# A change to a kernel

A Trainium2 kernel in raw Bass. Each change is traced through the code before it is run; then its result is given, and at the end why.

## The inputs

From the reference program:

~~~python
D_MODEL = 1024
BATCH = 1
SEQ = 1024
DEPTH = 1
HEAD_DIM = 64
N_Q_HEADS = 8
N_KV_HEADS = 2
GROUP = N_Q_HEADS // N_KV_HEADS
ATTN_WIDTH = N_Q_HEADS * HEAD_DIM
KV_WIDTH = N_KV_HEADS * HEAD_DIM
WINDOW = 128
BLOCK = 128
ROPE_THETA = 10000.0
LRU_WIDTH = D_MODEL // 2
LRU_HEADS = 8
LRU_BLOCK = LRU_WIDTH // LRU_HEADS
LRU_C = 8.0
CONV_WIDTH = 4
N_EXPERTS = 32
TOP_K = 4
D_EXPERT = D_MODEL
SWIGLU_LIMIT = 7.0
SWIGLU_ALPHA = 1.702
MOE_CHUNK = 128
NORM_EPS = 1e-6
NEG_INF = -1e30
IN_SPLITS = (ATTN_WIDTH, KV_WIDTH, KV_WIDTH, LRU_WIDTH, LRU_WIDTH, D_MODEL, D_MODEL)
IN_WIDTH = sum(IN_SPLITS)
kernel_name = "hybrid_swa_sink_rglru_moe_block"
_drawn_inputs = setup_inputs
def setup_inputs(seed: int = 0) -> dict:
    key = jax.random.key(seed)
    ks = jax.random.split(key, 24)
    f32 = jnp.float32
    nrm = lambda k, shape, scale: jax.random.normal(k, shape, f32) * scale
    a0 = jax.random.uniform(ks[9], (DEPTH, LRU_WIDTH), f32, 0.9, 0.999)
    s0 = a0 ** (1.0 / LRU_C)
    lru_lambda = jnp.log(s0) - jnp.log1p(-s0)
    return {
        "x": nrm(ks[0], (BATCH, SEQ, D_MODEL), 1.0),
        "positions": jnp.broadcast_to(jnp.arange(SEQ, dtype=jnp.int32), (BATCH, SEQ)),
        "norm_mix_g": 1.0 + nrm(ks[1], (DEPTH, D_MODEL), 0.02),
        "w_in": nrm(ks[2], (DEPTH, D_MODEL, IN_WIDTH), D_MODEL ** -0.5),
        "conv_w": nrm(ks[3], (DEPTH, CONV_WIDTH, LRU_WIDTH), CONV_WIDTH ** -0.5),
        "conv_b": nrm(ks[4], (DEPTH, LRU_WIDTH), 0.01),
        "w_rg": nrm(ks[5], (DEPTH, LRU_HEADS, LRU_BLOCK, LRU_BLOCK), LRU_BLOCK ** -0.5),
        "b_rg": nrm(ks[6], (DEPTH, LRU_WIDTH), 0.01),
        "w_ig": nrm(ks[7], (DEPTH, LRU_HEADS, LRU_BLOCK, LRU_BLOCK), LRU_BLOCK ** -0.5),
        "b_ig": nrm(ks[8], (DEPTH, LRU_WIDTH), 0.01),
        "lru_lambda": lru_lambda,
        "attn_sinks": nrm(ks[10], (DEPTH, N_Q_HEADS), 0.5),
        "w_attn_o": nrm(ks[11], (DEPTH, ATTN_WIDTH, D_MODEL), ATTN_WIDTH ** -0.5),
        "w_lru_o": nrm(ks[12], (DEPTH, LRU_WIDTH, D_MODEL), LRU_WIDTH ** -0.5),
        "w_out": nrm(ks[13], (DEPTH, D_MODEL, D_MODEL), D_MODEL ** -0.5),
        "norm_ffn_g": 1.0 + nrm(ks[14], (DEPTH, D_MODEL), 0.02),
        "w_router": nrm(ks[15], (DEPTH, D_MODEL, N_EXPERTS), D_MODEL ** -0.5),
        "b_router": nrm(ks[16], (DEPTH, N_EXPERTS), 0.01),
        "w_gate_up": nrm(ks[17], (DEPTH, N_EXPERTS, D_MODEL, 2 * D_EXPERT), D_MODEL ** -0.5),
        "b_gate_up": nrm(ks[18], (DEPTH, N_EXPERTS, 2 * D_EXPERT), 0.01),
        "w_down": nrm(ks[19], (DEPTH, N_EXPERTS, D_EXPERT, D_MODEL), D_EXPERT ** -0.5),
        "b_down": nrm(ks[20], (DEPTH, N_EXPERTS, D_MODEL), 0.01),
        "norm_final_g": 1.0 + nrm(ks[21], (D_MODEL,), 0.02),
    }
def setup_inputs(seed=0):
    import zlib
    import numpy as np
    out = dict(_drawn_inputs(seed))
    spreads = {}
    factors = {'b_rg': 22.093,
     'b_ig': 7.015,
     'attn_sinks': 8.0,
     'b_gate_up': 8.0,
     'b_down': 8.0,
     'norm_final_g': 7.556}
    for name, (base, spread) in spreads.items():
        noise = np.random.default_rng([zlib.crc32(name.encode()), seed]).standard_normal(out[name].shape)
        drawn = base * np.exp(spread * noise) if base else spread * noise
        out[name] = __import__('jax').numpy.asarray(drawn.astype(out[name].dtype))
    for name, factor in factors.items():
        out[name] = (out[name] * factor).astype(out[name].dtype)
    return out
~~~

## The kernel

This version passes the check below. Parts that the changes do not touch are left out, as marked.

~~~python
import concourse.bass as bass
from concourse import mybir
from contextlib import ExitStack
import math
SEQ, D = 1024, 1024
P = 128
NT = SEQ // P
KD = D // P
HALF = 512
N_Q, N_KV, HD = 8, 2, 64
GROUP = N_Q // N_KV
QW, KVW, LW = N_Q * HD, N_KV * HD, D // 2
LM = LW // P
CONV = 4
NE, TOPK = 32, 4
# ... lines 16 to 22 left out
UNIT = KD * HALF
# ... lines 24 to 29 left out
OBUF = 3
BRANCH = [("x", m, th) for th in range(2) for m in range(LM)]
for q, m in enumerate((0, 2)):
    BRANCH += [("y", q, 0)] + [(g, m_, th) for m_ in (m, m + 1) for g in ("r", "i") for th in range(2)]
# ... lines 34 to 44 left out
def hybrid_decoder_block(nc, x, positions, norm_mix_g, w_in, conv_w, conv_b, w_rg, b_rg, w_ig, b_ig,
# ... lines 46 to 66 left out
    with ctx:
# ... lines 68 to 83 left out
        region_s = sb("region_s", [P, LM * SEQ])
# ... lines 85 to 88 left out
        w_hi = over("w_hi", [P, NBUF, 2 * HALF], at_ring, 2 * UNIT)
        w_lo = over("w_lo", [P, NBUF, 2 * HALF], at_ring, 3 * UNIT)
# ... lines 91 to 98 left out
        hT_hi, hT_lo = f32r_view("hT_hi", 4, [KD, SEQ]), f32r_view("hT_lo", 6, [KD, SEQ])
# ... lines 100 to 109 left out
        g_sb = [unit_view(half_slot(2 + b), KD) for b in range(2)]
        g_lo = [f32r_view(f"g_lo{b}", 1 + 0.5 * b, [KD, 2 * P]) for b in range(2)]
# ... lines 112 to 127 left out
        wu = [unit_view(p_, KD) for p_ in place]
# ... lines 129 to 147 left out
        sgate = [[take(HALF) for _ in range(2)] for _ in range(2)]
# ... lines 149 to 152 left out
        g_hi = [over(f"g_hi{n}", [P, 2 * P], at_m, 7 * SEQ + n * 2 * P)[:] for n in range(2)]
        o_hi, o_lo = pieces("o_hi", OBUF, HALF), pieces("o_lo", OBUF, HALF)
        ow_hi = pieces("ow_hi", 2 * GROUP, P)
# ... lines 156 to 168 left out
        gsig = [take(HALF) for _ in range(2)]
        act_rows = [take(HALF) for _ in range(2)]
        glu = take(HALF)
# ... lines 172 to 200 left out
        gmix = sb("gmix", [P, KD])
# ... lines 202 to 216 left out
        psum = ctx.enter_context(nc.psum_tensor("psum", [P, 8 * HALF], f32))
        def bank(n, count=1):
            return psum[:, n * HALF:(n + count) * HALF]
# ... lines 220 to 227 left out
        gates_in = [sem(f"gates_in{j}") for j in range(2)]
# ... lines 229 to 233 left out
        qkv_mm, rope_done, v_done, qkT_mm, qkT_done = (
            sem(n) for n in ("qkv_mm", "rope_done", "v_done", "qkT_mm", "qkT_done"))
        score_mm, score_read, negm_done, exp_done, prob_done = (
            sem(n) for n in ("score_mm", "score_read", "negm_done", "exp_done", "prob_done"))
        pT_mm, pT_done, pv_mm, oT_done = (sem(n) for n in ("pT_mm", "pT_done", "pv_mm", "oT_done"))
        gate_mm, sgate_done, merged_done = (sem(n) for n in ("gate_mm", "sgate_done", "merged_done"))
        gate_hi, gate_lo, o_hi_done, o_lo_done, ow_hi_done, o_mm = (
            sem(n) for n in ("gate_hi", "gate_lo", "o_hi_done", "o_lo_done", "ow_hi_done", "o_mm"))
# ... lines 242 to 275 left out
        def _(sp):
            def tiles(lo, hi):
                for t in range(lo, hi):
# ... lines 279 to 302 left out
            def gates(j):
                for q, off in enumerate((OFF_GA, OFF_GL)):
                    sp.dma_start(g_sb[j % 2][:, :, q * P:(q + 1) * P], w_in_v[:, :, off + P * j:off + P * (j + 1)]).then_inc(gates_in[j % 2], 16)
# ... lines 306 to 309 left out
            sp.wait_ge(qkv_mm, NT)
# ... lines 311 to 313 left out
            for j in range(2, KD):
                sp.wait_ge(gate_mm, KD * (j - 1))
                gates(j)
            sp.wait_ge(gate_mm, KD * KD - KD // 2)
            sp.dma_start(wo_sb[0], w_out_v[:, :, 0:HALF]).then_inc(wo_in[0], 16)
            sp.wait_ge(gate_mm, KD * KD)
            sp.dma_start(wo_sb[1], w_out_v[:, :, HALF:D]).then_inc(wo_in[1], 16)
            sp.wait_ge(o_mm, 16 * KD)
            def unit(i, e):
                col = (0, D, HALF, D + HALF, 0, HALF)[i]
                src = wgu_v if i < 4 else wdn_v
                s_ = src[:, e, :, col:col + HALF] if isinstance(e, int) else (
                    src[:, ds(e, 1), :, col:col + HALF].rearrange("p a k n -> p (a k) n"))
# ... lines 327 to 363 left out
        def _(pe):
            mm = nc.tensor.matmul
# ... lines 366 to 374 left out
            def three(dst, w_hi_, w_lo_, m_hi_, m_lo_, first, final):
                mm(dst, w_hi_, m_hi_, start=first, stop=False)
                mm(dst, w_hi_, m_lo_, start=False, stop=False)
                return mm(dst, w_lo_, m_hi_, start=False, stop=final)
            def branch(n):
                kind, m, th = BRANCH[n]
                if n >= 4:
                    pe.wait_ge(branch_out, n - 3)
                cols, toks = slice(m * P, (m + 1) * P), slice(th * HALF, (th + 1) * HALF)
                if kind in ("r", "i"):
                    if kind == "r" and th == 0:
                        pe.wait_ge(conv_done, m + 1)
                    mm(bank(4 + n % 4), bd[:, "ri".index(kind), m, :], xc[:, m, toks], start=True, stop=True).then_inc(branch_mm, 1)
                    return
                hi, lo = {"x": (wxr_hi, wxr_lo), "y": (wyr_hi, wyr_lo)}[kind]
                if kind == "x" and m == 0:
                    pe.wait_ge(hT_lo_done, 4 * (th + 1))
                for k in range(KD):
                    if m == 0 and th == 0:
                        pe.wait_ge(in_lo_done, IN_ORDER.index(kind) * KD + k + 1)
                    last = three(bank(4 + n % 4), hi[:, k, cols], lo[:, k, cols], hT_hi[:, k, toks], hT_lo[:, k, toks],
# ... lines 396 to 406 left out
            def project(b):
# ... lines 408 to 410 left out
                if b >= 3:
                    pe.wait_ge(oT_done, 2 * (b - 2))
                toks = slice(b * P, (b + 1) * P)
                for k in range(KD):
                    if b == 0:
                        pe.wait_ge(in_lo_done, 2 * KD + k + 1)
                    h_, l_ = hT_hi[:, k, toks], hT_lo[:, k, toks]
                    three(bank(1)[:, 0:2 * KVW], h_, l_, wkv_hi[:, k, :], wkv_lo[:, k, :], k == 0, k == KD - 1)
                for k in range(KD):
                    if b == 0:
                        pe.wait_ge(in_lo_done, 3 * KD + k + 1)
                    h_, l_ = hT_hi[:, k, toks], hT_lo[:, k, toks]
                    wide = [w[:, k, :].rearrange("p (g h d) -> p h g d", g=N_KV, h=GROUP) for w in (wq_hi, wq_lo)]
                    last = three(bank(0), h_, l_, wide[0], wide[1], k == 0, k == KD - 1)
                last.then_inc(qkv_mm, 1)
            def turn_qk(b):
                pe.wait_ge(rope_done, b + 1)
                if b == 0:
                    pe.wait_ge(branch_out, 32)
                if b >= 2:
                    pe.wait_ge(pT_done, 2 * (b - 1))
                for h in range(GROUP):
                    tr(bank(6)[:, h * P:(h + 1) * P], qk[:, 2 * h:2 * h + 2, :], ident[:])
                tr(bank(7)[:, 0:P], qk[:, N_Q:N_Q + 2, :], ident[:]).then_inc(qkT_mm, 1)
            def scores(b, g):
                pe.wait_ge(qkT_done, 2 * (b + 1))
                if b >= 1:
                    pe.wait_ge(score_read, 2 * (b - 1) + g + 1)
                for h in range(GROUP):
                    dst, q_ = bank(2 + 2 * g, 2)[:, h * 2 * P:(h + 1) * 2 * P], qT[64 * g:64 * g + 64, h, :]
                    if b % 4 < 3:
                        last = mm(dst, q_, kT[64 * g:64 * g + 64, b % 4 * P:(b % 4 + 2) * P], start=True, stop=True)
                    else:
                        mm(dst[:, 0:P], q_, kT[64 * g:64 * g + 64, 3 * P:4 * P], start=True, stop=True)
                        last = mm(dst[:, P:2 * P], q_, kT[64 * g:64 * g + 64, 0:P], start=True, stop=True)
                last.then_inc(score_mm, 1)
            def turn_prob(b, g):
                pe.wait_ge(prob_done, 2 * b + g + 1)
                if g == 0 and b + 1 < NT:
                    pe.wait_ge(qkT_done, 2 * (b + 2))
                if 2 * b + g >= 1:
                    pe.wait_ge(pT_done, 2 * b + g)
                for kb in range(2):
                    for h in range(GROUP):
                        last = tr(bank(6 + kb)[:, h * P:(h + 1) * P], prob[g][:, h, kb * P:(kb + 1) * P], ident[:])
                last.then_inc(pT_mm, 1)
            def values(b, g):
                pe.wait_ge(pT_done, 2 * b + g + 1)
                if b + 2 < NT:
                    pe.wait_ge(rope_done, b + 3)
                    pe.wait_ge(v_done, b + 3)
                if b >= 1:
                    pe.wait_ge(oT_done, 2 * (b - 1) + g + 1)
                for kb in range(2):
# ... lines 465 to 470 stand in the diff
                if s < NT:
# ... lines 472 to 505 stand in the diff
                    pe.wait_ge(merged_done, 2 * j)
                for k in range(GROUP):
                    for q in range(2):
                        r = (j * GROUP + k) * 2 + q
                        lo = (wao_lo, wlo_lo)[q][:, k, j * P:(j + 1) * P]
# ... lines 511 to 517 stand in the diff
            def router_T(t):
                pe.wait_ge(h2_done, t + 1)
                if t >= 1:
                    pe.wait_ge(h2T_done, t)
                for k in range(KD):
                    last = tr(bank(4, 2)[:, k * P:(k + 1) * P], h2[t % 2][:, k * P:(k + 1) * P], ident[:])
                last.then_inc(h2T_mm, 1)
            def router_mm(t):
                pe.wait_ge(h2T_done, t + 1)
                if t >= 1:
                    pe.wait_ge(logit_done, t)
                for k in range(KD):
                    last = mm(bank(6)[:, 0:NE], h2T[:, k * P:(k + 1) * P], wrt[:, k, :],
                              start=(k == 0), stop=(k == KD - 1))
                last.then_inc(logit_mm, 1)
            def rank(t):
                pe.wait_ge(mask_done, t + 1)
                if t >= 1:
                    pe.wait_ge(rank_read, t)
                for s in range(t + 1):
                    last = mm(bank(7)[:, 0:NE], (tri_b if s == t else ones_b)[:], mask_b[:, s, :],
                              start=(s == 0), stop=(s == t))
                last.then_inc(rank_mm, 1)
            for t in range(NT + 3):
                if t < NT:
                    if t >= 2:
                        pe.wait_ge(x2_done, t - 1)
                    pe.wait_ge(m_lo_done, t + 1)
                    for half in range(2):
                        for k in range(KD):
                            if t == 0 and k % 2 == 0:
                                pe.wait_ge(wo_lo_done, half * 4 + k // 2 + 1)
                            left = m_lo[:, k, t * P:(t + 1) * P]
                            right = slice(k * HALF, (k + 1) * HALF)
                            acc = bank(2 * (t % 2) + half)
                            mm(acc, m_hi[t % 2][:, k, :], wo_hi[half][:, right], start=(k == 0), stop=False)
                            mm(acc, left, wo_hi[half][:, right], start=False, stop=False)
                            last = mm(acc, m_hi[t % 2][:, k, :], wo_lo[half][:, right], start=False, stop=(k == KD - 1))
                    last.then_inc(wo_mm, 1)
                if 2 <= t < NT + 2:
                    router_mm(t - 2)
                if 1 <= t <= NT:
                    router_T(t - 1)
                if t >= 3:
                    rank(t - 3)
            for s in range(NT):
                last = mm(bank(1)[:, 0:NE], ones_b[:], mask_b[:, s, :], start=(s == 0), stop=(s == NT - 1))
# ... lines 565 to 583 left out
            BIAS_COL = (0, D, HALF, D + HALF, 2 * D, 2 * D + HALF)
            with pe.Fori(0, MAXS // 2) as pair:
                for u in range(2):
                    j = pair * 2 + u
                    with pe.If(j < total):
                        _, _, tail, before, more, _, _ = load_step(pe, j)
                        def bias(dst, i, c, width, rows):
                            return mm(dst, sel_cur[0:96, u, 0:rows], bias3[0:96, BIAS_COL[i] + c:BIAS_COL[i] + c + width],
                                      start=False, stop=True)
                        def piece(n):
                            i, k0 = sub_unit(n)
                            buf = n % NBUF
                            hi, lo = (rows_hi, rows_lo) if i < 4 else (act_hi, act_lo)
                            pe.wait_ge(hi_done, j * SUBS + n + 1)
                            for q in range(2):
                                ks = slice((k0 + q) * P, (k0 + q + 1) * P)
                                wh = w_hi[:, buf, q * HALF:(q + 1) * HALF]
                                mm(bank(i), hi[:, ks], wh, start=(k0 + q == 0), stop=False)
                                mm(bank(i), lo[:, ks], wh, start=False, stop=False)
                            pe.wait_ge(lo_done, j * SUBS + n + 1)
                            for q in range(2):
                                last = mm(bank(i), hi[:, (k0 + q) * P:(k0 + q + 1) * P], w_lo[:, buf, q * HALF:(q + 1) * HALF],
                                          start=False, stop=False)
                            last.then_inc(sub_mm, 1)
                            if k0 + 2 == KD:
                                if i == 0:
                                    pe.wait_ge(sel_ready, j + 1)
                                bias(bank(i), i, 0, HALF, P).then_inc(unit_mm[i], 1)
                        def tail_product(dst, units, stat_of):
                            for k in range(KD):
                                for q in range(QUART):
                                    i, c = units[q // 2], QC * (q % 2)
                                    mm(dst[TAIL * q:TAIL * (q + 1), :], stat_of(k), wu[i][:, k, c:c + QC], start=(k == 0), stop=False)
# ... lines 617 to 662 left out
        def _(act):
            with nc.allow_non_contiguous_dma("small vectors, one element per partition"):
                act.dma_start(gmix[:], norm_mix_g[0].rearrange("(k p) -> p k", p=P)).then_inc(gmix_in, 16)
            act.wait_ge(eps_built, 1)
            def square(t):
# ... lines 668 to 670 left out
                act.activation(rms[:, 0, t:t + 1], ssq[:, 0, t:t + 1], ACT.Sqrt, bias=eps[:], scale=1.0 / D).then_inc(rms_done, 1)
            def hT_high(t):
                act.wait_ge(xT_done, t + 1)
                act.activation(hT_hi[:, :, t * P:(t + 1) * P], bank(2 * (t % 2), 2).rearrange("p (k n) -> p k n", k=KD),
                               ACT.Copy).then_inc(hT_hi_done, 1)
            def in_high(dst, src, arrived):
                act.wait_ge(arrived, 16)
                for k in range(KD):
                    act.activation(dst[:, k, :], src[:, k, :], ACT.Copy, scale=gmix[:, k:k + 1]).then_inc(in_hi_done, 1)
            def branch_copy(n):
                kind, m, th = BRANCH[n]
                act.wait_ge(branch_mm, n + 1)
                if kind in ("r", "i"):
                    dst = xr[:, m, 3 + th * HALF:3 + (th + 1) * HALF] if kind == "r" else igate[:, m, th * HALF:(th + 1) * HALF]
                    act.activation(dst, bank(4 + n % 4), ACT.Sigmoid, bias=(brg if kind == "r" else big)[:, m:m + 1]).then_inc(branch_out, 1)
                else:
                    dst = xr[:, m, 3 + th * HALF:3 + (th + 1) * HALF] if kind == "x" else lruT[:, m, th * HALF:(th + 1) * HALF]
                    act.activation(dst, bank(4 + n % 4), ACT.Copy).then_inc(branch_out, 1)
            for t in range(NT // 2):
                square(t)
                if t >= 1:
                    hT_high(t - 1)
            hT_high(NT // 2 - 1)
            act.wait_ge(gmix_in, 16)
            in_high(wxr_hi, wxr_sb, wxr_in)
            for t in range(NT // 2, NT):
                square(t)
                hT_high(t)
            for n in range(4):
                branch_copy(n)
            in_high(wyr_hi, wyr_sb, wyr_in)
            for n in range(4, 8):
                branch_copy(n)
            act.wait_ge(clam_exp, 1)
            act.activation(clam[:, 1, :], clam[:, 0, :], ACT.Exp, scale=-1.0).then_inc(clam_exp, 1)
            for n in range(8, 26):
                branch_copy(n)
            def decay(m):
                act.wait_ge(ix_done, m + 1)
                act.activation(xc[:, m, :], xr[:, m, 3:3 + SEQ], ACT.Exp, scale=clam[:, 5, m:m + 1]).then_inc(expa_done, 1)
                act.wait_ge(expa_done, 2 * m + 1)
                act.activation(xr[:, m, 3:3 + SEQ], xr[:, m, 3:3 + SEQ], ACT.Tanh, scale=clam[:, 5, m:m + 1]).then_inc(expa_done, 1)
            act.wait_ge(clam_done, 1)
            decay(0)
            decay(1)
            branch_copy(26)
            decay(2)
            decay(3)
            branch_copy(27)
            for m in range(LM):
                act.wait_ge(om_done, m + 1)
                act.activation(xr[:, m, 3:3 + SEQ], xr[:, m, 3:3 + SEQ], ACT.Sqrt, scale=-1.0).then_inc(sqrt_done, 1)
            branch_copy(28)
            act.wait_ge(sin_in, 1)
            act.activation(sin, sin, ACT.Sin).then_inc(sin_done, 1)
            act.activation(cos, cos, ACT.Sin).then_inc(sin_done, 1)
            branch_copy(29)
            in_high(wkv_hi, wkv_sb, wkv_in)
            branch_copy(30)
            branch_copy(31)
            in_high(wq_hi, wq_sb, wq_in)
# ... lines 732 to 737 stand in the diff
                    act.wait_ge(qkT_mm, b + 1)
                    if b >= 1:
                        act.wait_ge(score_mm, 2 * b)
                    act.activation(qT, bank(6), ACT.Copy).then_inc(qkT_done, 1)
                    act.activation(kT[:, (b + 1) % 4 * P:((b + 1) % 4 + 1) * P], bank(7)[:, 0:P], ACT.Copy).then_inc(qkT_done, 1)
                if s >= 2:
                    b = s - 2
# ... lines 745 to 754 stand in the diff
                                       ACT.Copy).then_inc(oT_done, 1)
                if 1 <= s <= NT:
                    b = s - 1
                    for g in range(N_KV):
                        act.wait_ge(negm_done, 2 * b + g + 1)
                        for h in range(GROUP):
                            gh = GROUP * g + h
                            act.activation(prob[g][:, h, :], prob[g][:, h, :], ACT.Exp, bias=negm[:, gh:gh + 1],
                                           accum_out=sume[:, gh:gh + 1])
                        act.activation(esink[:, GROUP * g:GROUP * (g + 1)], esink[:, GROUP * g:GROUP * (g + 1)],
                                       ACT.Exp).then_inc(exp_done, 1)
# ... lines 766 to 778 stand in the diff
                    act.wait_ge((wao_in, wlo_in)[q], (32, 16)[q])
                if r >= 8:
                    act.wait_ge(o_mm, 2 * (r - 8) + 2)
                act.activation(ow_hi[r % 8], (wao_sb, wlo_sb)[q][:, k, j * P:(j + 1) * P], ACT.Copy).then_inc(ow_hi_done, 1)
            def out_high(p_):
                r, th = p_ // 2, p_ % 2
                k, q = r // 2 % 4, r % 2
# ... lines 786 to 796 stand in the diff
                for p_ in range(16 * j, 16 * j + OBUF):
                    out_high(p_)
                act.wait_ge(gate_mm, KD * (j + 1))
                if j >= 1:
# ... lines 801 to 807 stand in the diff
                        gate_high((j + 1) * KD + 1)
                    out_high(p_)
            def h2T_out(t):
                act.wait_ge(h2T_mm, t + 1)
                if t >= 1:
                    act.wait_ge(logit_mm, t)
                act.activation(h2T, bank(4, 2), ACT.Copy).then_inc(h2T_done, 1)
            def wo_high(q):
                half = q // 4
                if q % 4 == 0:
                    act.wait_ge(wo_in[half], 16)
                    act.wait_ge(gate_mm, (KD * KD - KD // 2, KD * KD)[half])
                cols = slice((q % 4) * D, (q % 4 + 1) * D)
                act.activation(wo_hi[half][:, cols], wo_sb[half].rearrange("p k n -> p (k n)")[:, cols],
                               ACT.Copy).then_inc(wo_hi_done, 1)
            def merged_high(t):
                if t % 4 == 0:
                    act.wait_ge(merged_done, 2 * KD - 1 + t // 4)
                if t >= 2:
                    act.wait_ge(wo_mm, t - 1)
                act.activation(m_hi[t % 2][:], merged[:, :, t * P:(t + 1) * P], ACT.Copy).then_inc(m_hi_done, 1)
            def gate_exp(t):
                act.wait_ge(gexp_in, t + 1)
                act.activation(gate4[:, t, :], gate4[:, t, :], ACT.Exp, accum_out=gsum[:, t:t + 1]).then_inc(gexp_done, 1)
            wo_high(0)
            wo_high(1)
            merged_high(0)
            for q in range(2, 8):
                wo_high(q)
            merged_high(1)
            for t in range(NT):
                act.wait_ge(x2_done, t + 1)
                if t >= 2:
                    act.wait_ge(h2T_mm, t - 1)
                    act.wait_ge(h2_out[t % 2], 16 * (t // 2))
                act.activation(h2[t % 2], xb[t % 2], ACT.Square, accum_out=ssq[:, 1, t:t + 1]).then_inc(ssq_done, 1)
                act.wait_ge(ssq_done, NT + t + 1)
                act.activation(rms[:, 1, t:t + 1], ssq[:, 1, t:t + 1], ACT.Sqrt, bias=eps[:], scale=1.0 / D).then_inc(rms_done, 1)
                if t + 2 < NT:
                    merged_high(t + 2)
                if t >= 1:
                    h2T_out(t - 1)
                if t >= 3:
                    gate_exp(t - 3)
# ... lines 852 to 854 left out
            def rowsT_out():
                act.activation(rows_hi[:], bank(6, 2), ACT.Copy).then_inc(rowsT_done, 1)
            def high(n, j):
# ... lines 858 to 861 left out
                act.activation(w_hi[:, n % NBUF, :], place[i][:, k0 * HALF:(k0 + 2) * HALF], ACT.Copy).then_inc(hi_done, 1)
            act.sem_inc(y_done)
            act.sem_inc(ty_done)
            act.activation(ssq[:, 2, 0:1], eps, ACT.Sigmoid)
# ... lines 866 to 871 left out
            with act.Fori(0, MAXS // 2) as pair:
                for u in range(2):
                    j = pair * 2 + u
                    with act.If(j < total):
                        _, _, tail, before, more, _, _ = load_step(act, j)
                        def sigmoid(half):
                            act.wait_ge(unit_mm[2 * half], j + 1)
                            act.activation(gsig[half], bank(2 * half), ACT.Sigmoid, scale=ALPHA).then_inc(gsig_done, 1)
                        def actT_out(half):
                            act.wait_ge(actT_mm, j * 2 + half + 1)
                            act.activation(act_hi[:, half * HALF:(half + 1) * HALF], bank(2 * half), ACT.Copy).then_inc(actT_done, 1)
                        def output(half):
                            act.wait_ge(unit_mm[4 + half], j + 1)
                            act.activation(yrow[u][:, half * HALF:(half + 1) * HALF], bank(4 + half), ACT.Copy,
                                           scale=meta[:, u, 1:2].bitcast(f32)).then_inc(y_done, 1)
                        for n in range(NBUF, SUBS):
# ... lines 888 to 893 left out
                            if n == 17:
                                with act.If(tail > 0):
                                    wait_reg(act, trowsT_mm, before + 1)
                                    act.activation(rowsT_tail, bank(7)[:, 0:KD * TAIL], ACT.Copy).then_inc(trowsT_done, 1)
                            if n == 19:
                                with act.If(tail > 0):
                                    wait_reg(act, tgate_mm, before + 2)
                                    act.activation(tail_sig, bank(1)[:, 0:QC], ACT.Sigmoid, scale=ALPHA).then_inc(tgsig_done, 1)
                            if n == 20:
                                actT_out(1)
                        with act.If(tail > 0):
                            wait_reg(act, tactT_mm, before + 1)
                            act.activation(actT_tail, bank(3)[:, 0:2 * P], ACT.Copy).then_inc(tactT_done, 1)
# ... lines 907 to 918 left out
                        with act.If(tail > 0):
                            wait_reg(act, tdown_mm, before + 2)
                            wait_reg(act, tadded, before * 16 + 16)
                            act.activation(yrow_t, bank(3)[:, QC:2 * QC], ACT.Copy,
                                           scale=meta_t[:, u, 1:2].bitcast(f32)).then_inc(ty_done, 1)
                        act.nop()
            for t in range(NT):
# ... lines 926 to 928 left out
                act.activation(rms[:, 2, t:t + 1], ssq[:, 2, t:t + 1], ACT.Sqrt, bias=eps[:], scale=1.0 / D).then_inc(rms_done, 1)
        @block.gpsimd
        def _(pool):
            g = nc.gpsimd
            steps = [0]
            def then(ins):
                steps[0] += 1
                ins.then_inc(pool_step, 1)
                pool.wait_ge(pool_step, steps[0])
# ... lines 938 to 1036 left out
            for half in (slice(0, HALF), slice(HALF, 3 * QC), slice(3 * QC, D)):
# ... lines 1038 to 1080 left out
        def _(dve):
            v = nc.vector
            steps = [0]
            def then(ins):
                steps[0] += 1
                ins.then_inc(dve_step, 1)
                dve.wait_ge(dve_step, steps[0])
# ... lines 1088 to 1094 left out
            def hT_low(t):
                dve.wait_ge(hT_hi_done, t + 1)
                v.tensor_tensor(out=hT_lo[:, :, t * P:(t + 1) * P], in0=bank(2 * (t % 2), 2).rearrange("p (k n) -> p k n", k=KD),
                                in1=hT_hi[:, :, t * P:(t + 1) * P].bitcast(f32), op=ALU.subtract).then_inc(hT_lo_done, 1)
            in_at = [0]
            def in_low(dst, src, hi):
                for k in range(KD):
                    in_at[0] += 1
                    dve.wait_ge(in_hi_done, in_at[0])
                    v.scalar_tensor_tensor(out=dst[:, k, :], in0=src[:, k, :], scalar=gmix[:, k:k + 1], in1=hi[:, k, :].bitcast(f32),
# ... lines 1105 to 1184 left out
            for s in range(NT + 1):
                if s < NT:
                    dve.wait_ge(qkv_mm, s + 1)
# ... lines 1188 to 1204 left out
                if s >= 1:
                    b = s - 1
                    for g in range(N_KV):
                        hs = slice(GROUP * g, GROUP * (g + 1))
# ... lines 1209 to 1211 left out
                        v.scalar_tensor_tensor(out=prob[g], in0=bank(2 + 2 * g, 2).rearrange("p (h k) -> p h k", h=GROUP),
                                               scalar=HD ** -0.5, in1=bc((mask[:] if b else mask_first)[:, None, :], [P, GROUP, 2 * P]),
                                               op0=ALU.mult, op1=ALU.add).then_inc(score_read, 1)
                        dve.wait_ge(score_read, 2 * b + g + 1)
                        then(v.tensor_reduce(out=mx[:, hs], in_=prob[g], axis=AX, op=ALU.max))
                        then(v.tensor_tensor(out=mx[:, hs], in0=mx[:, hs], in1=sink[:, hs], op=ALU.max))
                        then(v.tensor_scalar(negm[:, hs], mx[:, hs], -1.0, None, ALU.mult))
                        v.tensor_tensor(out=esink[:, hs], in0=sink[:, hs], in1=negm[:, hs], op=ALU.add).then_inc(negm_done, 1)
                    for g in range(N_KV):
                        hs = slice(GROUP * g, GROUP * (g + 1))
                        dve.wait_ge(exp_done, 2 * b + g + 1)
                        then(v.tensor_tensor(out=rden[:, hs], in0=sume[:, hs], in1=esink[:, hs], op=ALU.add))
                        then(v.reciprocal(rden[:, hs], rden[:, hs]))
                        v.tensor_tensor(out=prob[g], in0=prob[g], in1=bc(rden[:, hs, None], [P, GROUP, 2 * P]),
                                        op=ALU.mult).then_inc(prob_done, 1)
            def gate_low(n):
                j, k = n // KD, n % KD
                dve.wait_ge(gate_hi, n + 1)
                v.scalar_tensor_tensor(out=g_lo[j % 2][:, k, :], in0=g_sb[j % 2][:, k, :], scalar=gmix[:, k:k + 1],
                                       in1=g_hi[n % 2].bitcast(f32), op0=ALU.mult, op1=ALU.subtract).then_inc(gate_lo, 1)
            def wo_low(q):
                half, cols = q // 4, slice((q % 4) * D, (q % 4 + 1) * D)
                dve.wait_ge(wo_hi_done, q + 1)
                v.tensor_tensor(out=wo_lo[half][:, cols], in0=wo_sb[half].rearrange("p k n -> p (k n)")[:, cols],
                                in1=wo_hi[half][:, cols].bitcast(f32), op=ALU.subtract).then_inc(wo_lo_done, 1)
            def weight_low(r):
                j, k, q = r // 8, r // 2 % 4, r % 2
                cols = slice(j * P, (j + 1) * P)
                dve.wait_ge(ow_hi_done, r + 1)
                v.tensor_tensor(out=(wao_lo, wlo_lo)[q][:, k, cols], in0=(wao_sb, wlo_sb)[q][:, k, cols],
                                in1=ow_hi[r % 8].bitcast(f32), op=ALU.subtract)
            def out_low(p_):
                r, th = p_ // 2, p_ % 2
                k, q = r // 2 % 4, r % 2
                dve.wait_ge(o_hi_done, p_ + 1)
                v.tensor_tensor(out=o_lo[p_ % OBUF], in0=(oT, lruT)[q][:, k, th * HALF:(th + 1) * HALF],
                                in1=o_hi[p_ % OBUF].bitcast(f32), op=ALU.subtract).then_inc(o_lo_done, 1)
            def bias_part(j):
                if j == 0:
                    dve.wait_ge(bias_in, 96)
                    then(v.tensor_copy(bias3[0:96, :], bstage[0:96, :]))
                if j == 1:
                    then(v.tensor_tensor(out=bstage[0:96, :], in0=bstage[0:96, :], in1=bias3[0:96, :], op=ALU.subtract))
                if j == 2:
                    v.tensor_copy(bias3[32:64, :], bstage[32:64, :])
                    then(v.tensor_copy(bias3[64:96, :], bstage[64:96, :]))
                if j == 3:
                    then(v.tensor_tensor(out=bstage[64:96, :], in0=bstage[64:96, :], in1=bias3[64:96, :], op=ALU.subtract))
                if j == 4:
                    v.tensor_copy(bias3[64:96, :], bstage[64:96, :]).then_inc(bias_done, 1)
# ... lines 1262 to 1270 stand in the diff
                for p_ in range(16 * j, 16 * (j + 1)):
                    if p_ == 16 * j + 14 and j + 1 < KD:
                        gate_low((j + 1) * KD)
                        gate_low((j + 1) * KD + 1)
                    out_low(p_)
                if j == KD - 1:
                    wo_low(0)
                    wo_low(1)
                for th in range(2):
# ... lines 1280 to 1288 stand in the diff
                v.tensor_tensor(out=logit[:, t, :], in0=bank(6)[:, 0:NE], in1=brt[:], op=ALU.add).then_inc(logit_done, 1)
                dve.wait_ge(logit_done, t + 1)
                then(v.max(top_v[:, t, :], logit[:, t, :]))
                v.tensor_tensor(out=gate4[:, t, :], in0=top_v[:, t, 0:TOPK], in1=bc(top_v[:, t, 0:1], [P, TOPK]),
                                op=ALU.subtract).then_inc(gexp_in, 1)
                then(v.max_index(top_i[:, t, :], top_v[:, t, :], logit[:, t, :]))
                then(v.tensor_copy(top_f[:, t, :], top_i[:, t, :]))
                then(v.tensor_tensor(out=oh4[:, t], in0=bc(iota_e[:, None, :], [P, TOPK, NE]),
                                     in1=bc(top_f[:, t, 0:TOPK, None], [P, TOPK, NE]), op=ALU.is_equal))
                with nc.allow_low_precision(reason="zeros and ones"):
                    v.tensor_reduce(out=mask_b[:, t, :], in_=oh4[:, t].rearrange("p k e -> p e k"), axis=AX,
                                    op=ALU.max).then_inc(mask_done, 1)
            def place_rows(t):
                dve.wait_ge(gexp_done, t + 1)
                then(v.reciprocal(gsum[:, t:t + 1], gsum[:, t:t + 1]))
                if t == 0:
                    dve.wait_ge(entry_built, 2)
                v.tensor_tensor(out=entry[:, t, :, 1].bitcast(f32), in0=gate4[:, t, :], in1=bc(gsum[:, t:t + 1], [P, TOPK]), op=ALU.mult)
                dve.wait_ge(rank_mm, t + 1)
                v.scalar_tensor_tensor(out=at_slot[:, t, :], in0=iota_e[:], scalar=float(SEQ), in1=bank(7)[:, 0:NE],
                                       op0=ALU.mult, op1=ALU.add).then_inc(rank_read, 1)
                dve.wait_ge(rank_read, t + 1)
                then(v.tensor_tensor(out=oh4[:, t], in0=oh4[:, t], in1=bc(at_slot[:, t, None, :], [P, TOPK, NE]), op=ALU.mult))
                then(v.tensor_reduce(out=slot_f[:, t, :], in_=oh4[:, t], axis=AX, op=ALU.add))
                v.tensor_copy(slot_i[:, t, :], slot_f[:, t, :]).then_inc(slot_done, 1)
            def merged_low(t):
                dve.wait_ge(m_hi_done, t + 1)
                v.tensor_tensor(out=m_lo[:, :, t * P:(t + 1) * P], in0=merged[:, :, t * P:(t + 1) * P],
                                in1=m_hi[t % 2][:].bitcast(f32), op=ALU.subtract).then_inc(m_lo_done, 1)
            merged_low(0)
            for q in range(2, 8):
                wo_low(q)
            merged_low(1)
            dve.wait_ge(gffn_in, 16)
            for t in range(NT):
                dve.wait_ge(wo_mm, t + 1)
                dve.wait_ge(xb_in[t % 2], 16 * (t // 2 + 1))
                v.tensor_tensor(out=xb[t % 2], in0=bank(2 * (t % 2), 2), in1=xb[t % 2], op=ALU.add).then_inc(x2_done, 1)
                dve.wait_ge(rms_done, NT + t + 1)
                v.reciprocal(rinv[:, 1, t:t + 1], rms[:, 1, t:t + 1]).then_inc(rinv_done, 1)
                dve.wait_ge(rinv_done, NT + t + 1)
                v.scalar_tensor_tensor(out=h2[t % 2], in0=xb[t % 2], scalar=rinv[:, 1, t:t + 1], in1=gffn,
                                       op0=ALU.mult, op1=ALU.mult).then_inc(h2_done, 1)
                if t + 2 < NT:
# ... lines 1333 to 1352 left out
            p_ = bc(iota_p, [P, NE])
            then(v.tensor_tensor(out=ended, in0=cinc, in1=p_, op=ALU.is_le))
            then(v.tensor_reduce(out=tab_c[:, 0:1], in_=ended, axis=AX, op=ALU.add))
            then(v.tensor_scalar(tab_c[:, 0:1], tab_c[:, 0:1], float(NE - 1), None, ALU.min))
            then(v.tensor_tensor(out=begun, in0=cexc, in1=p_, op=ALU.is_le))
# ... lines 1358 to 1374 left out
            later, now = slice(1, NJ), slice(0, MAXS + 1)
# ... lines 1376 to 1390 left out
            def low(n, j):
                i, k0 = sub_unit(n)
                dve.wait_ge(hi_done, j * SUBS + n + 1)
                v.tensor_tensor(out=w_lo[:, n % NBUF, :], in0=place[i][:, k0 * HALF:(k0 + 2) * HALF],
# ... lines 1395 to 1403 left out
            with dve.Fori(0, MAXS // 2) as pair:
                for u in range(2):
                    j = pair * 2 + u
                    with dve.If(j < total):
# ... lines 1408 to 1431 left out
                        def actT_low(half):
                            dve.wait_ge(actT_done, j * 2 + half + 1)
                            v.tensor_tensor(out=act_lo[:, half * HALF:(half + 1) * HALF], in0=bank(2 * half),
                                            in1=act_hi[:, half * HALF:(half + 1) * HALF].bitcast(f32),
# ... lines 1436 to 1490 left out
~~~

## The check

Each version is built for the chip and then run in the instruction-level simulator with its race detector on. The run must end, and the outputs must be finite and agree with the reference within bounds. A version can fail by a data race, a semaphore race, a deadlock, NaN or inf, wrong values, a read of memory that it has not written, or a refusal by the build. The simulator fills memory that was never written with NaN and refuses most reads of bytes that still belong to an earlier tile.

## Change 1, to the kernel above

~~~diff
--- before.py
+++ after.py
@@ -465,6 +465,26 @@
                     last = mm(bank(g)[64 * g:64 * g + 64, :], vrow[:, (b + kb) % 4, 64 * g:64 * g + 64],
                               pT[:, kb * HALF:(kb + 1) * HALF], start=(kb == 0), stop=(kb == 1))
                 last.then_inc(pv_mm, 1)
+            def gate_bank(th, q):
+                return bank(2 + 2 * th + q)
+            def out_bank(th, q):
+                return bank((6 + 2 * th + q) % 8)
+            def gate_piece(n):
+                j, k = n // KD, n % KD
+                first, final = k == 0, k == KD - 1
+                hi, lo = g_hi[n % 2], g_lo[j % 2][:, k, :]
+                if n == 0:
+                    pe.wait_ge(score_read, 2 * NT)
+                pe.wait_ge(gate_lo, n + 1)
+                for q in range(2):
+                    cols = slice(q * P, (q + 1) * P)
+                    for th in range(2):
+                        mm(gate_bank(th, q), hi[:, cols], hT_hi[:, k, th * HALF:(th + 1) * HALF], start=first, stop=False)
+                    for th in range(2):
+                        mm(gate_bank(th, q), hi[:, cols], hT_lo[:, k, th * HALF:(th + 1) * HALF], start=False, stop=False)
+                    for th in range(2):
+                        last = mm(gate_bank(th, q), lo[:, cols], hT_hi[:, k, th * HALF:(th + 1) * HALF], start=False, stop=final)
+                last.then_inc(gate_mm, 1)
             for s in range(NT + 2):
                 if 1 <= s <= NT:
                     turn_qk(s - 1)
@@ -472,34 +492,33 @@
                     project(s)
                 if s >= 2:
                     turn_prob(s - 2, 0)
+                if s == NT + 1:
+                    gate_piece(0)
+                    gate_piece(1)
                 if 1 <= s <= NT:
                     scores(s - 1, 0)
                 if s >= 2:
                     values(s - 2, 0)
+                    if s == NT + 1:
+                        gate_piece(2)
                     turn_prob(s - 2, 1)
+                if s == NT + 1:
+                    gate_piece(3)
+                    gate_piece(4)
                 if 1 <= s <= NT:
                     scores(s - 1, 1)
                 if s >= 2:
                     values(s - 2, 1)
+            for n in range(5, KD):
+                gate_piece(n)
             pe.wait_ge(oT_done, 2 * NT)
             pe.wait_ge(lru_done, LM)
             for j in range(KD):
                 if j >= 1:
                     pe.wait_ge(sgate_done, 4 * j)
-                for k in range(KD):
-                    n = j * KD + k
-                    first, final = k == 0, k == KD - 1
-                    hi, lo = g_hi[n % 2], g_lo[j % 2][:, k, :]
-                    pe.wait_ge(gate_lo, n + 1)
-                    for q in range(2):
-                        cols = slice(q * P, (q + 1) * P)
-                        for th in range(2):
-                            mm(bank(2 * th + q), hi[:, cols], hT_hi[:, k, th * HALF:(th + 1) * HALF], start=first, stop=False)
-                        for th in range(2):
-                            mm(bank(2 * th + q), hi[:, cols], hT_lo[:, k, th * HALF:(th + 1) * HALF], start=False, stop=False)
-                        for th in range(2):
-                            last = mm(bank(2 * th + q), lo[:, cols], hT_hi[:, k, th * HALF:(th + 1) * HALF], start=False, stop=final)
-                    last.then_inc(gate_mm, 1)
+                if j >= 1:
+                    for k in range(KD):
+                        gate_piece(j * KD + k)
                 if j == 0:
                     pe.wait_ge(pT_done, 2 * NT)
                 else:
@@ -511,7 +530,7 @@
                         for th in range(2):
                             p_ = 2 * r + th
                             pe.wait_ge(o_lo_done, p_ + 1)
-                            last = three(bank(4 + 2 * th + q), ow_hi[r % 8], lo, o_hi[p_ % OBUF], o_lo[p_ % OBUF],
+                            last = three(out_bank(th, q), ow_hi[r % 8], lo, o_hi[p_ % OBUF], o_lo[p_ % OBUF],
                                          k == 0, k == GROUP - 1)
                             last.then_inc(o_mm, 1)
             pe.wait_ge(merged_done, 2 * KD)
@@ -732,6 +751,13 @@
             act.wait_ge(branch_out, 32)
             for m in range(LM):
                 act.activation(lruT[:, m, :], lruT[:, m, :], ACT.Gelu_apprx_tanh).then_inc(gelu_done, 1)
+            def gate_high(n):
+                j, k = n // KD, n % KD
+                if k == 0:
+                    act.wait_ge(gates_in[j % 2], 32 * (j // 2 + 1))
+                if n >= 2:
+                    act.wait_ge(gate_mm, n - 1)
+                act.activation(g_hi[n % 2], g_sb[j % 2][:, k, :], ACT.Copy, scale=gmix[:, k:k + 1]).then_inc(gate_hi, 1)
             for s in range(NT + 2):
                 if 1 <= s <= NT:
                     b = s - 1
@@ -745,10 +771,17 @@
                     if b == 0:
                         act.wait_ge(lru_done, LM)
                     for g in range(N_KV):
+                        if b == NT - 1 and g == 0:
+                            act.wait_ge(qkv_mm, NT)
+                            gate_high(0)
+                            gate_high(1)
                         act.wait_ge(pT_mm, 2 * b + g + 1)
                         if 2 * b + g >= 1:
                             act.wait_ge(pv_mm, 2 * b + g)
                         act.activation(pT, bank(6, 2), ACT.Copy).then_inc(pT_done, 1)
+                        if b == NT - 1:
+                            gate_high(2 + 2 * g)
+                            gate_high(3 + 2 * g)
                         act.wait_ge(pv_mm, 2 * b + g + 1)
                         act.activation(oT[64 * g:64 * g + 64, :, b * P:(b + 1) * P],
                                        bank(g)[64 * g:64 * g + 64, :].rearrange("p (h q) -> p h q", h=GROUP),
@@ -766,13 +799,6 @@
             act.wait_ge(lru_done, LM)
             act.wait_ge(pT_mm, 2 * NT)
             act.wait_ge(pv_mm, 2 * NT)
-            def gate_high(n):
-                j, k = n // KD, n % KD
-                if k == 0:
-                    act.wait_ge(gates_in[j % 2], 32 * (j // 2 + 1))
-                if n >= 2:
-                    act.wait_ge(gate_mm, n - 1)
-                act.activation(g_hi[n % 2], g_sb[j % 2][:, k, :], ACT.Copy, scale=gmix[:, k:k + 1]).then_inc(gate_hi, 1)
             def weight_high(r):
                 j, k, q = r // 8, r // 2 % 4, r % 2
                 if r < 2:
@@ -786,11 +812,10 @@
                 if p_ >= OBUF:
                     act.wait_ge(o_mm, p_ - OBUF + 1)
                 act.activation(o_hi[p_ % OBUF], (oT, lruT)[q][:, k, th * HALF:(th + 1) * HALF], ACT.Copy).then_inc(o_hi_done, 1)
-            gate_high(0)
-            gate_high(1)
             for j in range(KD):
                 for k in range(2, KD):
-                    gate_high(j * KD + k)
+                    if j * KD + k >= 6:
+                        gate_high(j * KD + k)
                     weight_high(8 * j + k - 2)
                 weight_high(8 * j + 6)
                 weight_high(8 * j + 7)
@@ -801,7 +826,7 @@
                     act.wait_ge(merged_done, 2 * j)
                 for th in range(2):
                     for q in range(2):
-                        act.activation(sgate[th][q], bank(2 * th + q), ACT.Sigmoid).then_inc(sgate_done, 1)
+                        act.activation(sgate[th][q], bank(2 + 2 * th + q), ACT.Sigmoid).then_inc(sgate_done, 1)
                 for p_ in range(16 * j + OBUF, 16 * (j + 1)):
                     if p_ == 16 * j + 14 and j + 1 < KD:
                         gate_high((j + 1) * KD)
@@ -1262,9 +1287,12 @@
                     dve.wait_ge(bias_done, 1)
             gate_low(0)
             gate_low(1)
+            for n in range(2, 6):
+                gate_low(n)
             for j in range(KD):
                 for k in range(2, KD):
-                    gate_low(j * KD + k)
+                    if j * KD + k >= 6:
+                        gate_low(j * KD + k)
                     weight_low(8 * j + k - 2)
                 weight_low(8 * j + 6)
                 weight_low(8 * j + 7)
@@ -1280,9 +1308,9 @@
                     dve.wait_ge(o_mm, 16 * j + 12 + th + 1)
                     dve.wait_ge(sgate_done, 4 * j + 2 * th + 2)
                     mg = merged[:, j, th * HALF:(th + 1) * HALF]
-                    v.tensor_tensor(out=mg, in0=sgate[th][0], in1=bank(4 + 2 * th), op=ALU.mult)
+                    v.tensor_tensor(out=mg, in0=sgate[th][0], in1=bank((6 + 2 * th) % 8), op=ALU.mult)
                     dve.wait_ge(o_mm, 16 * j + 14 + th + 1)
-                    then(v.tensor_tensor(out=sgate[th][1], in0=sgate[th][1], in1=bank(5 + 2 * th), op=ALU.mult))
+                    then(v.tensor_tensor(out=sgate[th][1], in0=sgate[th][1], in1=bank((7 + 2 * th) % 8), op=ALU.mult))
                     v.tensor_tensor(out=mg, in0=mg, in1=sgate[th][1], op=ALU.add).then_inc(merged_done, 1)
             def top(t):
                 dve.wait_ge(logit_mm, t + 1)
~~~

### Trace

1. Hunks in order.
 - PE: adds `gate_bank` (2+2*th+q), `out_bank` ((6+2*th+q)%8) and `gate_piece(n)` with waits on `score_read` and `gate_lo`, inc on `gate_mm`.
 - PE attention loop: at s = NT+1 = 9, pieces 0 to 4 are interleaved; pieces 5 to 7 follow the loop. For j >= 1 the pieces stay in the j loop.
 - PE output product: banks 4 to 7 become 6, 7, 0, 1.
 - ACT: `gate_high` moves up; at b = 7 it runs for n = 0 to 5 after a wait on `qkv_mm`. Later loops skip n < 6. Sigmoid reads banks 2 to 5.
 - DVE: `gate_low(2..5)` moves ahead of the weight parts; the merge reads banks 6/0 and 7/1.

2. Gate banks against scores. Is the last score tile read before a gate matmul overwrites it? Scores use `bank(2 + 2 * g, 2)`, so banks 2,3 and 4,5. The DVE read incs `score_read` itself, twice per b, 16 in all. `gate_piece(0)` waits `score_read, 2 * NT` = 16. At s = 9 no `scores` call runs (`1 <= s <= NT` is false), so nothing rewrites these banks. That closes it.

3. Gate banks against the rest of attention while the accumulation groups are open. At s = 9 PE issues turn_prob(7,0) on banks 6,7, pieces 0,1 on 2 to 5, values(7,0) on bank 0, piece 2, turn_prob(7,1) on 6,7, pieces 3,4, values(7,1) on bank 1, then pieces 5 to 7. The Trainium skill's PSUM page says `first_mm` clears the written bits of one whole bank on the quadrants written. No interleaved instruction starts in banks 2 to 5, so k = 0 with `start=True` and seven later pieces with `start=False` keep their sums. Each of the four banks holds one group.

4. Does the new interleave lock up? PE, ACT and DVE by hand:
 - DVE finishes b = 7: `prob_done` = 16, needing `exp_done` 16 from ACT at s = 8. It then stands at `gate_low(0)`, waiting `gate_hi` 1.
 - ACT at s = 9, g = 0: `qkv_mm` 8 is met by project(7) at s = 7. `gates_in[0]` 32 comes from two DMAs of 16. gate_high(0) and (1) have no `gate_mm` wait. Then `pT_mm` 15 comes from turn_prob(7,0), issued by PE before piece 0. `pv_mm` 14 is older. pT is copied, `pT_done` 15.
 - gate_high(2) waits `gate_mm` 1: piece 0 needs `gate_lo` 1, from gate_low(0). gate_high(3) waits `gate_mm` 2: piece 1, `gate_lo` 2. Both precede values(7,0) on PE. Met.
 - ACT waits `pv_mm` 15: values(7,0) needs `pT_done` 15 and `oT_done` 13. Met.

5. g = 1. ACT waits `pT_mm` 16. PE must first pass piece 2, `gate_lo` 3, from gate_high(2), which ACT issued before its `pv_mm` wait. turn_prob(7,1) then needs `prob_done` 16 and `pT_done` 15. ACT copies pT and runs gate_high(4), waiting `gate_mm` 3 (piece 2 done), and gate_high(5), waiting `gate_mm` 4. Piece 3 needs `gate_lo` 4, already reachable from gate_high(3). Piece 4 needs `gate_lo` 5 from gate_high(4). values(7,1) then needs `pT_done` 16 and `oT_done` 14. ACT's `pv_mm` 16 is met. No cycle.
 A link not printed is what stands ahead of `sp.wait_ge(qkv_mm, NT)` (lines 306 to 309), where gates(0) and gates(1) must be issued. A wait there on the end of attention would close a cycle.

6. The tail of j = 0. Piece 5 needs `gate_lo` 6: gate_high(5) is done and DVE's loop `range(2, 6)` covers n = 5. ACT then runs weight_high(0..3) at k = 2..5, gate_high(6) at k = 6 waiting `gate_mm` 5 (piece 4), weight_high(4), gate_high(7) waiting 6, and the rest. DVE runs weight_low(0..3), gate_low(6), weight_low(4), gate_low(7): the same order. For j = 1, n = 8 and 9 come at p_ = 30-16 = 14, then k = 2 gives 10 >= 6, so every n from 8 on runs once. Total `gate_mm` is 64; the SP thresholds 8*(j-1), 60 and 64 keep their meaning.

7. Reuse of `g_hi`. Can gate_high(n) overwrite a half that DVE still reads? It waits `gate_mm` n-1, so piece n-2 is complete, and that piece waited `gate_lo` n-1, inc'd by the DVE read. For n = 4: piece 2, `gate_lo` 3. Closed. `g_lo[0]` is rewritten for n = 16 after `gate_mm` 15, beyond all of j = 0.

8. First writes to `g_hi` and `g_lo` now come earlier. Old order put ACT's waits on `pT_mm` 16 and `pv_mm` 16 before gate_high(0). Does either buffer overlie something live in the last attention block? `g_hi` sits at `at_m, 7*SEQ`; `g_lo` at units 1 and 1.5. ACT has passed `lru_done` at b = 0 and `qkv_mm` 8, so LRU buffers and projection weights are finished. DVE's softmax work precedes gate_low. `prob`, `pT`, `vrow`, `ident` or `oT` could be live, and the lines that place them are left out. This stays an open hazard without printed evidence. `ow_hi`, `o_hi` and `sgate` are still written after those ACT waits, so their protection is kept. `hT_hi` and `hT_lo` were read by every projection and stay in place for gates in both versions.

9. Output banks at j = 0. Banks 6,7: the last reader is ACT's pT copy, and PE waits `pT_done, 2 * NT`. Banks 0,1: the last reader is ACT's oT copy, and PE waits `oT_done, 2 * NT` before the j loop. Both hold. For j >= 1, `merged_done, 2 * j` precedes the products. DVE reads match: th = 0 gives 6 and 7; th = 1 gives 8%8 = 0 and 9%8 = 1, as in `out_bank`. The DVE waits 16*j+12+th+1 and 16*j+14+th+1 count the same p_ order as before.

10. Gate banks across j. Sigmoid reads 2+2*th+q after `gate_mm` 8*(j+1); PE waits `sgate_done` 4*j before piece 8*j. At j = 1 that is 4, all four banks read. An unconverted reader of the old banks would be wrong; both the sigmoid and the two DVE products are converted.

11. Is the next phase safe with swapped banks? For t = 0, x2 matmuls write banks 0,1, now last read by DVE at j = 7, th = 1. PE waits `merged_done` 16. The first product has no inc of its own, but the second DVE product carries `then`, and the add carrying `merged_done` follows on the strict-FIFO engine and reads `mg`, which the first product wrote. Old banks 4 to 7 used the same shape of release for router_T. Banks 2,3 at t = 1 and banks 4,5 in router_T: ACT's last sigmoid is covered because DVE waited `sgate_done` 32 before `merged_done` 16. Banks 6 and 7 for logits and rank follow `merged_done` too.

12. Operand rules. Copies keep shapes [P, 256]; matmuls write 512 fp32 columns, one bank each. `gate_high` uses only names defined earlier (`g_hi`, `g_sb`, `gmix`), and `gmix_in` was waited for. No buffer is added, so space is unchanged.

13. Weighing. Every semaphore chain and bank swap traced holds. The riskiest new access is the early write of `g_hi`/`g_lo` during block 7; the printed `qkv_mm` 8 and the earlier `lru_done` release the plausible predecessors, but the overlay lines are unseen. The riskiest PSUM access, gate matmuls into banks 2 to 5, is closed by `pe.wait_ge(score_read, 2 * NT)`. The forecast is a pass, with a hidden overlay race as the remaining doubt.

Verdict before the run: it passes the check (chance of passing: 82 in 100).

### Result

The version failed with a data race.

~~~text
RaceCondition: Single-core race (core 0)
READ(region_s) without proper synchronization with prior op WRITE(region_s) which is Activation instruction #242, but this READ is only synchronized with Activation instructions through #241.
Prior Instruction I-5072 : ACT Activation wait:S[pv_mm]>=16 out=[dt.float32@region_s_set+263040:[[4096, 64], [1024, 4], [1, 128]]] in=[dt.float32@psum_set+262656:[[4096, 64], [1, 512]], 0, 1, 0] func=ActivationFunctionType.Copy  update:S[oT_done]++1
Current Instruction I-5091 : ACT Activation out=[dt.float32r@o_hi1_72_set:[[512, 128], [1, 512]]] in=[dt.float32@region_s_set+512:[[4096, 128], [1, 512]], 0, 1, 0] func=ActivationFunctionType.Copy  update:S[o_hi_done]++1
~~~

## Trying a fix

The WRITE is the ACT copy behind `pv_mm` 16, `values(7, 1)`: 263040 = 64*4096 + 896, partition 64, column 896, so block 7 of `oT`, incrementing `oT_done`. The READ at +512 into `o_hi1` is `out_high(1)`: k = 0, q = 0, th = 1, columns 512 to 1023. ACT's `pv_mm` wait shows the matmul ended, not that ACT's following copy did. Before the change every gate piece stood behind PE's `pe.wait_ge(oT_done, 2 * NT)`, so ACT's later `gate_mm` waits carried that copy's completion. Moving pieces 0 to 7 ahead of it removed the edge; ACT's program order does not replace it. A repair must make ACT observe `oT_done` 16 before `out_high`. Waiting there keeps the gates early; DVE's `out_low` inherits the order through `o_hi_done`.

~~~diff
--- before.py
+++ after.py
@@ -800,4 +800,5 @@
             act.wait_ge(pT_mm, 2 * NT)
             act.wait_ge(pv_mm, 2 * NT)
+            act.wait_ge(oT_done, 2 * NT)
             def weight_high(r):
                 j, k, q = r // 8, r // 2 % 4, r % 2
~~~

The sixteenth `oT_done` comes from ACT's own last copy, issued before this wait, and its `pv_mm` 16 is already reached, so no cycle arises. 16 is also the final count, leaving no uncounted increment. All later `oT` reads on ACT and DVE become ordered. PE's own wait still guards banks 0 and 1. No space is added. The remaining doubt is a left-out line that relied on `gate_mm` implying finished attention. Chance of passing: 88 in 100.

The patched version passed the check.

The pass confirms that ACT's missing wait was the fault, and it cures it; the patched version was not run on a chip. The wait stands a little early: `weight_high(0)` to `weight_high(7)`, `gate_high(6)`, `gate_high(7)` and `out_high(0)` do not need it. The same wait under an `if p_ == 1:` in `out_high` would be tighter. Nor must it be `oT_done`, as the try has it: by the message's count of Activation instructions, `gate_mm` 7 at that place would also order the read, since piece 6 needs `gate_high(6)`, which ACT issues after the copy. All the change's moves are kept. The forecast's doubt about left-out lines did not come true in simulation.

## Why change 1 failed

The rule is the checker's: a read on the engine that made the write still needs synchronisation. The Trainium skill's Vector engine page agrees, with a ScalarE case measured stale. There one intervening Vector instruction removed the stale read; here eleven ACTIVATEs stand between writer and reader, so stale data on a chip looks unlikely, though not proven; not run.

`out_high(0)` stops at token 511 and `out_high(2)` reads `lruT`; later calls wait for `o_mm`, whose products follow PE's wait.

The trace in hindsight. Step 8 stopped short: "`ow_hi`, `o_hi` and `sgate` are still written after those ACT waits, so their protection is kept." That is true of the destinations, but the step never asked about the source `oT`.

Step 9 had the key line, "PE waits `oT_done, 2 * NT` before the j loop", but asked only about banks 0 and 1. The diff shows the gate products of j = 0 leaving the far side of that wait, and `out_high` shows no `o_mm` wait for `p_ < OBUF`.

Step 11's sentence on old banks 4 to 7 names only `router_T` as the next writer. It writes banks 4 and 5; bank 6 goes to `router_mm` and bank 7 to `rank`. The release holds all the same.

The overlay doubt of step 8 did not come true in simulation: the patched version leaves the early `g_hi` and `g_lo` writes as they are and passes. Step 13 was therefore wrong to call those writes the riskiest new access and an overlay race the remaining doubt; the access that failed, ACT's read of `oT`, was never traced.

To carry over. When work moves ahead of a wait on one engine, list every consumer on other engines that relied on the moved work's semaphore to imply that wait, including a read by the same engine that made the awaited write, and see whether another wait still carries the order.
